# A change to a kernel

A Trainium2 kernel in Tile. Each change is traced through the code before it is run; then its result is given, and at the end why.

## The inputs

From the reference program:

~~~python
D_MODEL = 2048
BATCH = 1
SEQ = 256
DEPTH = 1
CHUNK = 64
D_MIX = D_MODEL
D_MLSTM = D_MIX // 2
MLSTM_HEADS = 4
MLSTM_HEAD_DIM = D_MLSTM // MLSTM_HEADS
D_RGLRU = D_MIX - D_MLSTM
RG_BLOCKS = 8
RG_BLOCK_DIM = D_RGLRU // RG_BLOCKS
CONV_WIDTH = 4
RG_C = 8.0
D_FF = 5632
FFN_WEIGHT = 0.5
ALPHA = float((2 * DEPTH) ** 0.25)
BETA = float((8 * DEPTH) ** -0.25)
LN_EPS = 1e-5
N_SUBLAYERS = 3
IN_COLS = 4 * D_MLSTM + 2 * MLSTM_HEADS + 2 * D_RGLRU
kernel_name = "hybrid_mlstm_rglru_macaron_block"
_drawn_inputs = setup_inputs
def setup_inputs(seed: int = 0) -> dict:
    key = jax.random.key(seed)
    ks = jax.random.split(key, 24)
    nrm = jax.random.normal
    f32 = jnp.float32
    x = nrm(ks[0], (BATCH, SEQ, D_MODEL), f32)
    c = nrm(ks[1], (BATCH, D_MODEL), f32)
    w_ada = nrm(ks[2], (DEPTH, D_MODEL, N_SUBLAYERS * 3 * D_MODEL), f32) * D_MODEL ** -0.5
    b_ada = 0.01 * nrm(ks[3], (DEPTH, N_SUBLAYERS * 3 * D_MODEL), f32)
    ffn1_w13 = nrm(ks[4], (DEPTH, D_MODEL, 2 * D_FF), f32) * D_MODEL ** -0.5
    ffn1_w2 = nrm(ks[5], (DEPTH, D_FF, D_MODEL), f32) * (D_FF ** -0.5 * BETA)
    w_in = nrm(ks[6], (DEPTH, D_MODEL, IN_COLS), f32) * D_MODEL ** -0.5
    f_start = 4 * D_MLSTM + MLSTM_HEADS
    b_in = 0.01 * nrm(ks[7], (DEPTH, IN_COLS), f32)
    b_in = b_in.at[:, f_start:f_start + MLSTM_HEADS].add(
        jnp.linspace(3.0, 6.0, MLSTM_HEADS, dtype=f32))
    mlstm_norm_g = 1.0 + 0.02 * nrm(ks[8], (DEPTH, MLSTM_HEADS, MLSTM_HEAD_DIM), f32)
    rg_conv_w = nrm(ks[9], (DEPTH, CONV_WIDTH, D_RGLRU), f32) * CONV_WIDTH ** -0.5
    rg_conv_b = 0.01 * nrm(ks[10], (DEPTH, D_RGLRU), f32)
    rg_wa = nrm(ks[11], (DEPTH, RG_BLOCKS, RG_BLOCK_DIM, RG_BLOCK_DIM), f32) * RG_BLOCK_DIM ** -0.5
    rg_ba = 0.01 * nrm(ks[12], (DEPTH, D_RGLRU), f32)
    rg_wx = nrm(ks[13], (DEPTH, RG_BLOCKS, RG_BLOCK_DIM, RG_BLOCK_DIM), f32) * RG_BLOCK_DIM ** -0.5
    rg_bx = 0.01 * nrm(ks[14], (DEPTH, D_RGLRU), f32)
    a_pow = jax.random.uniform(ks[15], (DEPTH, D_RGLRU), f32, 0.9, 0.999)
    p = a_pow ** (1.0 / RG_C)
    rg_lambda = jnp.log(p) - jnp.log1p(-p)
    w_out = nrm(ks[16], (DEPTH, D_MIX, D_MODEL), f32) * (D_MIX ** -0.5 * BETA)
    ffn2_w13 = nrm(ks[17], (DEPTH, D_MODEL, 2 * D_FF), f32) * D_MODEL ** -0.5
    ffn2_w2 = nrm(ks[18], (DEPTH, D_FF, D_MODEL), f32) * (D_FF ** -0.5 * BETA)
    ln_g = 1.0 + 0.02 * nrm(ks[19], (DEPTH, N_SUBLAYERS, D_MODEL), f32)
    ln_b = 0.01 * nrm(ks[20], (DEPTH, N_SUBLAYERS, D_MODEL), f32)
    return {"x": x, "c": c, "w_ada": w_ada, "b_ada": b_ada,
            "ffn1_w13": ffn1_w13, "ffn1_w2": ffn1_w2,
            "w_in": w_in, "b_in": b_in, "mlstm_norm_g": mlstm_norm_g,
            "rg_conv_w": rg_conv_w, "rg_conv_b": rg_conv_b,
            "rg_wa": rg_wa, "rg_ba": rg_ba, "rg_wx": rg_wx, "rg_bx": rg_bx,
            "rg_lambda": rg_lambda, "w_out": w_out,
            "ffn2_w13": ffn2_w13, "ffn2_w2": ffn2_w2,
            "ln_g": ln_g, "ln_b": ln_b}
def setup_inputs(seed=0):
    import zlib
    import numpy as np
    out = dict(_drawn_inputs(seed))
    spreads = {}
    factors = {'b_ada': 4.294,
     'mlstm_norm_g': 8.0,
     'rg_conv_b': 8.0,
     'rg_ba': 8.0,
     'rg_bx': 8.0,
     'ln_b': 2.912}
    for name, (base, spread) in spreads.items():
        noise = np.random.default_rng([zlib.crc32(name.encode()), seed]).standard_normal(out[name].shape)
        drawn = base * np.exp(spread * noise) if base else spread * noise
        out[name] = __import__('jax').numpy.asarray(drawn.astype(out[name].dtype))
    for name, factor in factors.items():
        out[name] = (out[name] * factor).astype(out[name].dtype)
    return out
~~~

## The kernel

This version passes the check below. Parts that the changes do not touch are left out, as marked.

~~~python
from contextlib import ExitStack, contextmanager
from itertools import chain
import numpy as np
import concourse.bass as bass
import concourse.tile as tile
from concourse import mybir
from concourse._compat import with_exitstack
from concourse.masks import make_identity
F32 = mybir.dt.float32
F32R = mybir.dt.float32r
AF = mybir.ActivationFunctionType
ALU = mybir.AluOpType
P = 128
D = 2048
S = 256
KT = D // P
NT = S // P
DFF = 5632
NFF = DFF // P
H = 4
DH = 256
CW = 4
RG_C = 8.0
ALPHA = float(2.0 ** 0.25)
EPS = 1e-5
GRP = 8
STAGES = (3, 4, 4, 5)
RAMP = 24
KEPT = 3
EARLY = ((0, 0), (0, 1), (1, 0), (1, 1))
RAMP_RATE = (1.0, 0.8, 1.0, 0.6)
# ... lines 32 to 39 stand in the diff
D6 = "P1 t X t P5 X P6 P3 X P7 P1 P2 X P5 P4 X P6 P3 P2 X P7 P4"
class Held:
    def __init__(self, tile):
        self.tile = tile
    def __getitem__(self, key):
        if isinstance(self.tile, list):
            p, t, c = key
            return self.tile[t][p, c]
        return self.tile[key]
@with_exitstack
def block_kernel(ctx: ExitStack, tc: tile.TileContext, a: dict, out: bass.AP):
    nc = tc.nc
    cst = ctx.enter_context(tc.tile_pool(name="cst", bufs=1))
    big = ctx.enter_context(tc.tile_pool(name="big", bufs=1))
    wp = ctx.enter_context(tc.tile_pool(name="wp", bufs=1))
    psp = ctx.enter_context(tc.tile_pool(name="psp", bufs=8, space=bass.MemoryType.PSUM))
    sm = ctx.enter_context(tc.tile_pool(name="sm", bufs=4))
    ph = ctx.enter_context(tc.tile_pool(name="ph", bufs=1))
    def slot(name, dtype=F32):
        return ph.tile([P, SLOT], dtype, tag="slot", bufs=6, name=name)
    def spare():
        return [slot(w, F32R)[:, 0:2048] for w in ("sh", "sl")]
    def bank(name):
        return psp.tile([P, 512], F32, tag="ps", name=name)
    wide = [False]
    fixed = [False]
    n_raw = [1]
    def raw_tile(name):
        n_raw[0] += wide[0]
        if wide[0] and n_raw[0] % 3 == 0:
            return slot(name)[:, 0:D]
        return wp.tile([P, 2048], F32, tag="raw", bufs=4, name=name)
    credit = [0.0, 0.0]
    fine = [False]
    def load(src, name, into=None, raw=None):
        tick()
        if raw is None:
            raw = raw_tile("r" + name)
        queue().dma_start(raw, src)
        return raw, name, into
    def split(tile, act, low):
        raw, name, into = tile
        hi, lo = into() if into else [wp.tile([P, 2048], F32R, tag=w, bufs=3, name=w[0] + name) for w in ("hi", "lo")]
        step = 512 if fine[0] else 2048
        cols = [slice(c, c + step) for c in range(0, 2048, step)]
        for w in cols:
            act.copy(cut(hi, w), like(raw[:, w], hi))
        for w in cols:
            low.tensor_sub(cut(lo, w), like(raw[:, w], lo), cut(hi, w).bitcast(F32))
        return hi, lo
    def load_w(src, name, into=None):
        return split(load(src, name, into), nc.scalar, nc.vector)
    def cut(t, w):
        return t[:, w] if len(t.shape) == 2 else t[:, w.start // P:w.stop // P, :]
    def like(ap, t):
        return ap if len(t.shape) == 2 else ap.rearrange("p (a b) -> p a b", b=P)
    class Pinned:
        def __init__(self, engine):
            self.engine = engine
            self.last = None
        def __getattr__(self, op):
            def issue(*args, **kw):
                self.last = getattr(self.engine, op)(*args, **kw)
                tc.keep_in_program_order(self.last)
                return self.last
            return issue
    V, A, G, T, Q = (Pinned(e) for e in (nc.vector, nc.scalar, nc.gpsimd, nc.tensor, nc.sync))
    def queue():
        return Q if wide[0] or fixed[0] else nc.sync
    @contextmanager
    def behind():
        with ExitStack() as stack:
            for e in (V, A, G):
                stack.enter_context(tc.issue_after(e.last.ins))
            yield
    ident = cst.tile([P, P], F32, name="ident")
    make_identity(nc, ident)
    mhalf = cst.tile([P, 1], F32, name="mhalf")
    nc.gpsimd.memset(mhalf, -0.5)
    def rows_of(ps, col):
# ... lines 120 to 199 left out
    def ln_rows(s):
        gb = []
        for w in ("ln_g", "ln_b"):
            r = raw_tile(f"{w}{s}")
            nc.sync.dma_start(r, a[w][s:s + 1, :].to_broadcast([P, D]))
            gb.append(r)
# ... lines 206 to 264 left out
    def boundary(s, ps, hls, order, mm, sts, following, gated=False):
# ... lines 266 to 292 left out
        def norm(t, early={}):
# ... lines 294 to 309 left out
            for n in sorted(range(4), key=lambda n: n in early):
# ... lines 311 to 317 left out
                else:
                    V.scalar_tensor_tensor(x[:, t, c], early.get(n, x[:, t, c]), r, b[:, c], op0=ALU.mult, op1=ALU.add)
# ... lines 320 to 442 left out
        for k in (1, 2, 3):
            us[k] = u_of(0, pt[k], k, un.get(k))
# ... lines 445 to 464 left out
        for i, (ps, raw, k, j, first, last) in enumerate(whole):
# ... lines 466 to 468 left out
            for n in {turn_at: (0,), turn_at + 1: (1, 3)}.get(i, ()):
# ... lines 470 to 506 left out
        nxt.append(([ps0, ps1], nps, more_hl, raws))
# ... lines 508 to 520 left out
    def ffn(s, w13, w2, start, following):
# ... lines 522 to 545 left out
        def swiglu(b, t, g, v):
# ... lines 547 to 549 left out
            to_turn.append((b, t, sg))
# ... lines 551 to 702 left out
                new_h(gi)
                with tc.issue_after(evac[-1].ins):
                    nc.scalar.dma_start(bq, a["b_s"])
                    nc.scalar.dma_start(rgp, a["rgp"])
                to_make.extend((b, t, part[b, 0][t], part[b, 1][t]) for b in (4, 5) for t in range(NT))
                for t in range(NT):
                    swiglu(*to_make.pop(0))
                return
            if gi == 3:
                for t in range(NT):
                    nc.scalar.dma_start(x[:, t, :], a["x"][t * P:(t + 1) * P, :])
                scale_x()
            for b in range(grp[0] // 4, grp[-1] // 4 + 1):
                rows_block(b)
        def g2(gi):
            grp = groups[gi]
            hth, htl = hts[gi]
            nk = len(grp) // 4
            for n in range(4):
                c = slice(n * 512, (n + 1) * 512)
                pss = [bank(f"py{gi}_{n}_{t}") for t in range(NT)]
                for k in range(nk):
                    kg = grp[0] // 4 + k
                    end = mov_w(pss, load_w(w2[kg * 4 + n], f"w2{s}_{kg}_{n}"), hth, htl, k * 4,
                                k == 0, k == nk - 1)
                    if n or k:
                        turn_one(end)
                for t in range(NT):
                    if gi == 0:
                        evac.append(nc.scalar.copy(yacc[t][:, c], pss[t]))
                    else:
                        nc.vector.tensor_add(yacc[t][:, c], yacc[t][:, c], pss[t])
        ps_last = {}
        def g2_kept(gi):
            hth, htl = hts[gi]
            for t in range(NT):
                for n in range(4):
                    ps_last[t, n] = bank(f"tl{s}{t}{n}")
            for n in range(4):
                for k in range(2):
                    hl = load_w(w2[(2 * gi + k) * 4 + n], f"w2{s}_{2 * gi + k}_{n}")
                    for t in range(NT):
                        end = mov_t(ps_last[t, n], hl, hth, htl, k * 4, t, k == 0, False)
                    if n or k:
                        turn_one(end)
        ramp(start)
        credit[:] = 0.0, FFN1_RATE
        g2(0)
        for gi in range(2, len(groups)):
            g1(gi)
            if gi == len(groups) - 2:
                ada_until(s, 2, KT - 1)
                gate_rows(s, 0.5)
                credit[0] -= 2.0
            if gi == len(groups) - 1:
                credit[:] = 0.0, 0.0
                g2_kept(gi - 1)
            else:
                g2(gi - 1)
                if gi == len(groups) - 2:
                    for t in range(NT):
                        for n in range(4):
                            residual(s, t, n, yacc[t][:, n * 512:(n + 1) * 512], None)
        ada_until(s + 1, 1, KT - 1)
        hth, htl = hts[len(groups) - 1]
        credit[:] = 0.0, 0.0
        fine[0] = True
        hls = [load_w(w2[(NFF // 4 - 1) * 4 + n], f"w2{s}l{n}", (spare, half(0), half(1), None)[n]) for n in range(4)]
        boundary(s, ps_last, hls, ((0, 1, 2, 3), (3, 0, 1, 2)),
                 lambda ps, t, n: mov_t(ps, hls[n], hth, htl, 0, t, False, True), sts, following)
    def last_ffn(s, w13, w2):
        n_b = NFF // 4
        yacc = []
        sts = new_stats(s)
        hts, to_turn = {}, []
        steps, extras, n_prep = [], {}, [0]
        fixed[0] = True
        credit[:] = 0.0, 0.0
        def step(pe, prep=None, after=None):
            steps.append((pe, prep, after))
# ... lines 783 to 789 stand in the diff
                for f in late:
                    f()
# ... lines 792 to 798 stand in the diff
                late = after() or [] if after else []
            for f in late:
                f()
        def fresh(src, name, raw=None):
            return load(src, name, None, raw)
        def halves(tile, w="", into=None):
            return split((tile[0], tile[1] + w, into), A, V)
        def turn():
            def pe(_):
                b, t, sg = to_turn.pop(0)
                if b not in hts:
                    h = slot(f"ht{b}", F32R)[:, 0:2048].rearrange("p (w a b) -> p w a b", w=2, a=4)
                    hts[b] = h[:, 0], h[:, 1]
                now.append((b, t, bank(f"th{b}{t}")))
                for j in range(4):
                    T.transpose(now[0][2][:, j * P:(j + 1) * P], sg[:, j * P:(j + 1) * P], ident)
            def after():
                b, t, ps = now.pop()
                hth, htl = hts[b]
                tk = slice(t * P, (t + 1) * P)
                ps = ps.rearrange("p (a b) -> p a b", a=4)
                A.copy(hth[:, :, tk], ps)
                V.tensor_sub(htl[:, :, tk], ps, hth[:, :, tk].bitcast(F32))
            now = []
            step(pe, None, after)
        def x_step(kg, n, pss, k, last, after=None):
            def pe(hl):
                if n not in pss:
                    pss[n] = [bank(f"py{kg}_{n}_{t}") for t in range(NT)]
                mov_w(pss[n], hl, *hts[kg], 0, not k, last, T)
            step(pe, lambda: halves(fresh(w2[kg * 4 + n], f"w2{s}_{kg}_{n}")), after)
        def x_steps(kgs, ns):
            pss = {}
            def evac(n):
                if not yacc:
                    yacc.extend(slot(f"yacc{t}")[:, 0:D] for t in range(NT))
                c = slice(n * 512, (n + 1) * 512)
                for t in range(NT):
                    if kgs[0] == 0:
                        A.copy(yacc[t][:, c], pss[n][t])
                    else:
                        V.tensor_add(yacc[t][:, c], yacc[t][:, c], pss[n][t])
            for n in ns:
                yield lambda n=n: x_step(kgs[0], n, pss, 0, False)
                yield lambda n=n: x_step(kgs[1], n, pss, 1, True, lambda: evac(n))
        def first_group(passed):
            pg, ps, hl0, _ = passed
            pv, sg = [ps], []
            def pe(hl, k):
                if not k:
                    pv.append(bank(f"fv{s}b1"))
                mov_w(pv, hl or hl0, uh, ul, k * 4, k == 0, k == 3, T)
            def silu():
                for t in range(NT):
                    sg.append(sm.tile([P, 512], F32, tag="u", bufs=2, name=f"sg{s}0{t}"))
                    A.activation(sg[t], pg[t], AF.Silu)
            def done():
                for t in range(NT):
                    V.tensor_mul(sg[t], sg[t], pv[t])
                    to_turn.append((0, t, sg[t]))
            for k in range(4):
                step(lambda hl, k=k: pe(hl, k), (lambda k=k: halves(fresh(w13[4 + k], f"fv{s}b{k}"))) if k else None,
                     {0: silu, 3: done}.get(k))
        def plain_group(b):
            pss, sg = {}, []
            def pe(hl, p, k):
                if not k:
                    pss[p] = [bank(f"f{'gv'[p]}{s}{b}{t}") for t in range(NT)]
                mov_w(pss[p], hl, uh, ul, k * 4, k == 0, k == 3, T)
            def silu():
                for t in range(NT):
                    sg.append(sm.tile([P, 512], F32, tag="u", bufs=2, name=f"sg{s}{b}{t}"))
                    A.activation(sg[t], pss[0][t], AF.Silu)
            def done():
                for t in range(NT):
                    V.tensor_mul(sg[t], sg[t], pss[1][t])
                    to_turn.append((b, t, sg[t]))
            for p in range(2):
                for k in range(4):
                    step(lambda hl, p=p, k=k: pe(hl, p, k),
# ... lines 879 to 882 left out
        def sums(q, to):
            f = []
            def add(t):
                if not t:
                    f.append(raw_tile(f"sums{q}").rearrange("p (a b) -> p a b", b=P))
# ... lines 888 to 911 left out
        def fast_group(b, quads, xs, plan, row_c):
            i = 8 * b
            single = quads == 1
            dma = b in BY_DMA
# ... lines 916 to 922 left out
            def normal(key, hl, h, k0, t):
                seen_[key] = n = seen_.get(key, 0) + 1
# ... lines 925 to 934 left out
            def end(w, q):
                later = []
                done[w] = done.get(w, 0) + 1
# ... lines 938 to 953 left out
                for t, (key, g, v, first, last) in enumerate((("2", "1", "2", "P1", "P3"), ("4", "3", "5", "P7", "P7"))):
                    if ("g", t) not in made and seen_.get(key) == uses[key] and done.get(first) == quads:
# ... lines 956 to 958 left out
                    if ("g", t) in made and t not in made and done.get("V" if single else last) == (2 if single else quads):
                        made.add(t)
                        def product(t=t, g=g, v=v):
                            V.tensor_mul(f[g], f[g], f[v])
                            to_turn.append((b, t, f[g]))
                        later.append(product)
# ... lines 965 to 1026 left out
            for w in plan.split():
# ... lines 1028 to 1031 left out
                else:
                    q = count.get(w, 0)
# ... lines 1034 to 1058 left out
        for b in range(2, n_b - 1, 2):
            kgs = (b - 2, b - 1)
            if b in DOUBLE:
# ... lines 1062 to 1064 left out
            else:
                xs = x_steps(kgs, range(4))
                for i in range(2):
                    fast_group(b + i, 1, xs, S4, b > 2 and not DOUBLE)
            if b == 2 and DOUBLE:
# ... lines 1070 to 1128 left out
    def mixer(following):
# ... lines 1130 to 1136 left out
        def proj(i0, n, dst, after=None):
# ... lines 1138 to 1360 left out
        hls = {k: load_w(a["w_out"][k * 4 + 3], f"wo3{k}", {1: rows(8), 3: spare}.get(k)) for k in order[0]}
# ... lines 1362 to 1366 left out
    def start():
# ... lines 1368 to 1380 left out
        for t in range(NT):
# ... lines 1382 to 1394 left out
            mom.append((r, nb))
# ... lines 1396 to 1427 left out
def _layout(x, c, w_ada, b_ada, ffn1_w13, ffn1_w2, w_in, b_in, mlstm_norm_g, rg_conv_w, rg_conv_b, rg_wa, rg_ba,
# ... lines 1429 to 1442 left out
    for k in STAGES:
# ... lines 1444 to 1446 left out
        tiles.append(t.reshape(P, -1, 2048).transpose(1, 0, 2))
# ... lines 1448 to 1483 left out
~~~

## The check

Each version is built for the chip and then run in the instruction-level simulator with its race detector on. The run must end, and the outputs must be finite and agree with the reference within bounds. A version can fail by a data race, a semaphore race, a deadlock, NaN or inf, wrong values, a read of memory that it has not written, or a refusal by the build. The simulator fills memory that was never written with NaN and refuses most reads of bytes that still belong to an earlier tile. Tile gives a tile its slot at its first write; tiles of one tag take their slots in the order in which the code first writes them, while other ready work may be reordered; a deadlock over slots is found when the kernel is built.

## Change 1, to the kernel above

~~~diff
--- before.py
+++ after.py
@@ -32,8 +32,8 @@
 FFN1_RATE = 0.88
 MIX_RATE = 0.5
 SLOT = 2176
-DOUBLE = ()
-BY_DMA = ()
+DOUBLE = (4, 6, 8)
+BY_DMA = DOUBLE
 AHEAD = 3
 S4 = "P1 t X t P5 X P6 P3 X P7 P2 G P4 G X V V"
 S2 = "P1 t G t P5 X P6 P3 G P7 P2 X P4 V V"
@@ -783,7 +783,7 @@
             n_prep[0] += prep is not None
         def beside(fs, at=0, every=1):
             for k, f in enumerate(fs):
-                extras[n_prep[0] + at + k * every] = f
+                extras.setdefault(n_prep[0] + at + k * every, []).append(f)
         def flow():
             hls, late, n, m = {}, [], 0, 0
             for i, (pe, prep, after) in enumerate(steps):
@@ -792,7 +792,8 @@
                 while n < len(steps) and (n <= i or len(hls) < AHEAD):
                     if steps[n][1]:
                         hls[n] = steps[n][1]()
-                        extras.get(m, lambda: None)()
+                        for f in extras.get(m, ()):
+                            f()
                         m += 1
                     n += 1
                 pe(hls.pop(i, None))
~~~

### Trace

1. The diff, in order.
 - `DOUBLE = (4, 6, 8)`: selects the `if b in DOUBLE:` arm for three of the four pairs, turns on `if b == 2 and DOUBLE:`, and changes `row_c`.
 - `BY_DMA = DOUBLE`: makes `dma = b in BY_DMA` true for b = 4, 6, 8.
 - `extras.setdefault(..., []).append(f)`: the dictionary now holds lists instead of single callables.
 - `for f in extras.get(m, ()): f()`: runs every callable filed at a prep index. Affected tags, by the callables printed: `raw`, `slot`, `hi`/`lo`, `u`, `ps`.

2. Does the container change agree on both sides? The writer appends to a list and the reader iterates one, with an empty tuple as default. The inner `f` does shadow the `f` of `for f in late`, but that loop has finished by then, and the closing `for f in late:` rebinds it. Nothing stale is called.

3. Could the old form have hidden something the new form exposes? With one value per key, two `beside` calls landing on one index kept only the later. Now both run, in filing order. A dropped callable would leave its tile unwritten, so this direction removes a fault. Two callables at one index do enlarge the burst of work at that prep; if each takes a `raw` tile, two of the four buffers go at once. The calls to `beside` are left out, so that pressure cannot be counted.

4. Which pairs run? `n_b = NFF // 4` is 44 // 4 = 11, so `range(2, 10, 2)` gives 2, 4, 6, 8. At b = 2 the else arm runs as before; `row_c = b > 2 and not DOUBLE` is False, as it was at b = 2 before. The three others take the new arm, whose lines are left out. Block 10 lies outside the loop, unaffected by the tuple.

5. Do the plans supply the right X steps? `x_steps(kgs, range(4))` yields 4 × 2 = 8 closures. `S4` holds 4 X, two groups make 8. `D6` holds 6 X and `S2` holds 2; one of each also makes 8. `D6` names P1 to P7 twice each, which fits `quads` = 2; `S2` names each once with two V, which fits `"V" if single` reaching 2. How the omitted arm pairs the plans is not visible, but the counts fit this pairing.

6. Can an X step read an untransposed block? Take b = 4, `kgs` = (2, 3), with `D6` first: P1, t, X, t, P5, X. The first X uses `hts[2]`. The second X, after the second t, uses `hts[3]`. Each t's `after` issues `A.copy` and `V.tensor_sub` into the halves before the later X is traced, and Tile adds the waits.

7. Does `to_turn` hold entries when popped? Each fast group appends two, for t = 0 and 1, and both plans have two t. For two quads, t = 0 waits on two P3, and t = 1 on two P7; in `D6` the final P7 and P4 follow. The callables go into `later`, which `flow` runs before the next group's P1 `pe`, when filed through `after`. The first t comes after that P1. The pops find two entries, given that the `uses` counts agree; those are not shown.

8. Does the `slot` ring of 6 overflow? Two yacc tiles hold two. In the pair at 4, `ht2`, `ht3` are read until the last X while `ht4` is written at the second group's t. That is 2 + 3 = 5, plus any tile unseen. `ht5` comes in the next pair, after the last X of `kgs` (2, 3). No wait on a later instruction follows from these lines.

9. What does the DMA path add? The body behind `dma` is left out. The Trainium skill's DMA page says two DMAs through one engine are unordered and a dependent one must wait on the completion semaphore; Tile generates these semaphores for tile accesses. Whether an operand is illegal there cannot be read here.

10. PSUM: `bank` uses one tag with 8 buffers. An X pair holds two banks from k = 0 until `evac`. In `D6` between its two halves a P step may intervene, as in `S4`, so the residence is alike; the banks of P steps are not shown.

11. Weighing: no printed line fails. The riskiest access is the X read of `hts[3]` in the double pair, closed by the second `t` preceding the second `X` in `D6`. The remaining exposure is a slot deadlock from the denser extras or the unseen double arm, then wrong values. The forecast is a pass, with moderate confidence.

Verdict before the run: it passes the check (chance of passing: 64 in 100).

### Result

The version passed the check. It also gave the right result on a Trainium2 chip.

## Why change 1 passed

A near version produced NaN or inf:

~~~text
NonfiniteError: adag2_12117 has 128 nan elements, 6.25%
~~~

From that version to this one:

~~~diff
--- before.py
+++ after.py
@@ -784,5 +784,5 @@
         def beside(fs, at=0, every=1):
             for k, f in enumerate(fs):
-                extras[n_prep[0] + at + k * every] = f
+                extras.setdefault(n_prep[0] + at + k * every, []).append(f)
         def flow():
             hls, late, n, m = {}, [], 0, 0
@@ -793,5 +793,6 @@
                     if steps[n][1]:
                         hls[n] = steps[n][1]()
-                        extras.get(m, lambda: None)()
+                        for f in extras.get(m, ()):
+                            f()
                         m += 1
                     n += 1
~~~

The place that could most easily break is the schedule of side jobs in `beside`. The key is `n_prep[0] + at + k * every`, so two calls whose ranges overlap can compute the same prep index. With `extras[...] = f` the later callable replaces the earlier one without any error, and the earlier job is never issued. With `extras.setdefault(..., []).append(f)` and `for f in extras.get(m, ()): f()` every filed job runs.

The near version differs only in these lines and stopped with `adag2_12117 has 128 nan elements, 6.25%`. 6.25% is one part in sixteen: 128 of 2048 elements, which equals one `P`-wide piece of `D` = 2048, or one of `KT` = 16. That fits one dropped job, leaving never-written memory, which the simulator fills with NaN. Which two `beside` calls met, and on which index, is not printed; likely one of them runs only under `if b == 2 and DOUBLE:`, which the non-empty `DOUBLE` turns on. In the starting kernel the overwriting line also stands; `DOUBLE = ()` likely kept the keys distinct there. The rule comes from the code, a dictionary assignment keeps one value per key, together with the message.

The trace in hindsight. The forecast was right. Step 3 decided it: it asked what one value per key had hidden and concluded that the lost callable "would leave its tile unwritten", which the near run bears out. Step 11 then named a different place, the read of `hts[3]`, as riskiest, and kept from step 3 only the denser extras, not the lost callable.

Step 8 holds where it says "`ht5` comes in the next pair": the pair at b = 4 makes blocks 4 and 5, and the two t of each group turn the block made before it. The second group of that pair therefore turns block 4, and `ht5` is first written by the t of the next pair. That the left-out arm runs one `D6` and one `S2` group is a guess from the plans.

Steps 5, 7, 9 and 10 rested on left-out lines. The result settles the doubts about slots, banks and the DMA path.

To carry over. When a change alters the number of steps in a schedule whose side jobs are filed in a dictionary by computed index, check whether two filings can share a key, and whether the container keeps both.
